# A change to a kernel

A Trainium2 kernel in raw Bass. Each change is traced through the code before it is run; then its result is given, and at the end why.

## The inputs

From the reference program:

~~~python
D_MODEL = 1024
BATCH = 1
SEQ = 512
DEPTH = 2
GRID_W = 64
CTX_LEN = 256
MIX_WIDTH = D_MODEL
F_GROUPS = 4
F_CH = MIX_WIDTH // 2 // F_GROUPS
F_WIDTH = F_GROUPS * F_CH
H_DIFF = 4
DH = MIX_WIDTH // 2 // H_DIFF // 2
DV = 2 * DH
QK_WIDTH = H_DIFF * 2 * DH
ATT_WIDTH = H_DIFF * DV
F0 = 0
Q0 = F0 + F_WIDTH
K0 = Q0 + QK_WIDTH
V0 = K0 + QK_WIDTH
G0 = V0 + ATT_WIDTH
EVEN_IN = G0 + MIX_WIDTH
CONV_WIDTH = MIX_WIDTH
CONV_K = 3
ODD_IN = 4 * CONV_WIDTH
N_EVEN = (DEPTH + 1) // 2
N_ODD = DEPTH // 2
ROPE_BASE = 10000.0
Q_BLOCK = 128
EPS = 1e-6
ATTN_SCALE = DH ** -0.5
HEAD_DIM = 64
A_HEADS = 8
A_KV = 2
B_HEADS = 8
B_KV = 2
C_HEADS = 16
D_FF = 2816
WINDOW = 128
NA_KH = 8
NA_KW = 16
ROPE_THETA = 10000.0
EVEN_IN_2 = (A_HEADS + 2 * A_KV + B_HEADS + 2 * B_KV) * HEAD_DIM
EVEN_OUT = (A_HEADS + B_HEADS) * HEAD_DIM
ODD_IN_2 = 3 * C_HEADS * HEAD_DIM
ODD_OUT = C_HEADS * HEAD_DIM
NEG_INF = -1e30
_drawn_inputs = setup_inputs
def setup_inputs(seed=0):
    out = dict(first_inputs(seed))
    for name, value in second_inputs(seed + 1).items():
        if name != "x":
            out[name + "_2"] = value
    return out
def setup_inputs(seed=0):
    import zlib
    import numpy as np
    out = dict(_drawn_inputs(seed))
    spreads = {}
    factors = {'even_q_norm': 8.0,
     'even_k_norm': 8.0,
     'even_lambda_q1': 8.0,
     'even_subln': 6.927,
     'mix_norm_2': 2.692,
     'a_q_norm_2': 8.0,
     'a_k_norm_2': 8.0,
     'b_sink_2': 64.0,
     'c_rel_bias_2': 7.107}
    for name, (base, spread) in spreads.items():
        noise = np.random.default_rng([zlib.crc32(name.encode()), seed]).standard_normal(out[name].shape)
        drawn = base * np.exp(spread * noise) if base else spread * noise
        out[name] = __import__('jax').numpy.asarray(drawn.astype(out[name].dtype))
    for name, factor in factors.items():
        out[name] = (out[name] * factor).astype(out[name].dtype)
    return out
~~~

## The kernel

This version passes the check below. Parts that the changes do not touch are left out, as marked.

~~~python
import math
from contextlib import ExitStack
import concourse.bass as bass
from concourse import mybir
import numpy as np
P = 128
F32 = mybir.dt.float32
F32R = mybir.dt.float32r
ALU = mybir.AluOpType
ACT = mybir.ActivationFunctionType
AX = mybir.AxisListType
D = 1024
# ... lines 13 to 15 left out
DH = 64
# ... lines 17 to 21 left out
KT = D // P
# ... lines 23 to 26 left out
EPS = 1e-6
# ... lines 28 to 44 left out
for _name, _n in [("cv", 16), ("norm_g", 16), ("ada_b", 48), ("ffn1_g", 16), ("mix_g", 16),
                  ("ffn2_g", 16), ("final_g", 8), ("conv_w", 24), ("q_g", 1), ("k_g", 1), ("aq_g", 1),
# ... lines 47 to 50 left out
SCALE = DH ** -0.5
CALLS = []
# ... lines 53 to 64 left out
def calls_before(c, what):
    return sum(1 for x in CALLS[:c] if (x[2] is not None if what == "norm" else x[4]))
# ... lines 67 to 69 left out
def build(nc, wstream, vecs, lams, xt, ctxt, cmat, rope, dft, wmask, nmask, nbias, out):
    with ExitStack() as ctx:
        def sb(name, shape, dt=F32):
            return ctx.enter_context(nc.sbuf_tensor(name, shape, dt))
        def sem(name):
            return ctx.enter_context(nc.semaphore(name))
# ... lines 76 to 82 left out
        rt = sb("rt", [P, 4, TOK])
        tb = sb("tb", [P, 8, TOK])
# ... lines 85 to 89 left out
        pb = ctx.enter_context(nc.psum_tensor("pb", [P, 8, 512], F32))
        ident, ones, bones, rot_axial, rot_1d = (mat[:, i, :] for i in range(5))
        sq = [nb[:, 0, :], nb[:, 1, :]]
        acc, sd, rstd = nb[:, 2, :], nb[:, 3, :], nb[:, 4, :]
        def area(off, a, b):
            return ar[:, off:off + a * b].rearrange("p (a b) -> p a b", a=a)
        def vcol(name, i=0):
            return vec[:, VEC[name] + i:VEC[name] + i + 1]
        HA = [area(0, KT, KEYS), area(KT * KEYS, KT, KEYS)]
        DFTN = [[area(14336 + 4096 * m + 2048 * s, 4, TOK) for s in range(2)] for m in range(2)]
        FAB = [[area(22528 + 2048 * b + 1024 * s, 4, 256) for s in range(2)] for b in range(2)]
# ... lines 101 to 105 left out
        PTA = [[area(3072 * b + 1536 * s, 6, 2 * P) for s in range(2)] for b in range(2)]
        YA = [area(6144 + 4096 * s, KT, TOK) for s in range(2)]
        H = [area(4096 * s, KT, TOK) for s in range(2)]
# ... lines 109 to 114 left out
        E_PT = [[area(4096 * b + 2048 * s, 4, TOK) for s in range(2)] for b in range(2)]
        Y2 = [area(22528 + 4096 * s, KT, TOK) for s in range(2)]
        O_VY = [area(8192 + 4608 * s, 9, TOK) for s in range(2)]
        O_QK = [[[area(17408 + 2048 * b + 1024 * w + 512 * s, 1, TOK)[:, 0, :] for s in range(2)]
                 for w in range(2)] for b in range(2)]
        O_PT = [[area(21504 + 4096 * side + 2048 * s, 4, TOK) for s in range(2)] for side in range(2)]
        O_P = [tb[:, :, :].rearrange("p a b -> p (a b)")[:, 3 * P * i:3 * P * (i + 1)] for i in range(10)]
        def bias_buffer(hp):
            if hp % 2:
                return nb[:, 0:2, :].rearrange("p a b -> p (a b)")[:, 0:6 * P]
            return rt[:, 2:4, :].rearrange("p a b -> p (a b)")[:, 2 * P:8 * P]
# ... lines 126 to 137 left out
        s_raw = [sem(f"raw_loaded{i}") for i in range(RAW)]
        s_hi = sem("w_hi_split")
        s_still = sem("still_zero")
        s_split = sem("w_split")
        s_group = sem("groups_multiplied")
        s_ada = sem("ada_groups_multiplied")
        s_ev = sem("banks_evacuated")
        s_ld = {n: sem("loaded_" + n) for n in ("vec", "mat", "x", "ctx", "rope", "dft", "dftc", "x2", "wmask", "lams",
                                                 "nmask")}
        s_nb = [sem(f"loaded_bias{b}") for b in range(2)]
        s_dve = sem("dve_chain")
        s_csil = sem("c_silu")
        s_par = sem("params_ready")
        s_dft_hi, s_dft_lo = sem("dft_hi"), sem("dft_lo")
        s_fu_hi = sem("fourier_u_hi")
        s_f1, s_f2 = sem("fourier_step1"), sem("fourier_step2")
        s_fab_hi, s_fab_lo = sem("fourier_ab_hi"), sem("fourier_ab_lo")
        s_fo = sem("fourier_out")
        s_qsq, s_qss, s_qrot = sem("qk_square"), sem("qk_sums"), sem("qk_rotated")
        s_qrs, s_qm, s_qhi, s_qlo = sem("qk_rstd"), sem("qk_done"), sem("qk_hi"), sem("qk_lo")
        s_qcx = sem("k_ctx_evacuated")
        s_qgain = sem("qk_gained")
        s_vhi, s_vlo, s_vt = sem("v_hi"), sem("v_lo"), sem("v_turned")
        s_row = sem("modulation_rows")
        s_turned = sem("modulation_turned")
        s_czero = sem("c_windows_zeroed")
        s_cwin = sem("c_window_written")
# ... lines 165 to 170 stand in the diff
        ct = {n: sem("attn3_" + n) for n in ("s", "mx", "e", "p", "t", "hi", "lo", "o", "yhi", "ylo", "qk_hi", "bm", "r")}
        ht = {n: sem("conv_" + n) for n in ("s", "yhi", "ylo")}
        ft = {n: sem("ffn_" + n) for n in ("s", "a", "ahi", "alo")}
        NORMS = ["n0", "n0c", "n1", "n2", "n3", "n4", "n5", "n6", "n7", "n8"]
        ns = {n: sem(f"norm_{n}") for n in ("sq", "acc", "ss", "ln", "rs", "t", "hi", "lo")}
        s_out = sem("stored")
        TILE0, tiles = {}, 0
        for name, n in [("gate_in", 8), ("fourier", 4), ("k", 4), ("q", 4), ("v", 4), ("even_out", 8),
                        ("odd_in", 32), ("odd_out", 8), ("ffn0", 52), ("even2", 12), ("even2_out", 8),
                        ("ffn1", 52), ("ffn2", 52), ("odd2_v", 8), ("odd2_qk", 16), ("odd2_out", 8),
                        ("ffn3", 52)]:
            TILE0[name] = tiles
            tiles += n
# ... lines 184 to 190 stand in the diff
                    return 1
                return 0 if (what == "t" and k in LATER) else KT
            return sum(of(k) for k in NORMS[:NORMS.index(norm)])
        block = ctx.enter_context(nc.Block())
        def xtile(m):
            return x[:, m, :] if isinstance(m, int) else x[:, bass.ds(m, 1), :].rearrange("p o n -> p (o n)")
        def tile(a, m):
            return a[:, m, :] if isinstance(m, int) else a[:, bass.ds(m, 1), :].rearrange("p o n -> p (o n)")
        def by_column(ap):
            return ap.rearrange("p (r c) -> p c r", c=GRID_W)
        def col_order(ap):
            return ap.rearrange("p (c r) -> p c r", r=ROWS)
        @block.sync
        def _(sp):
# ... lines 205 to 213 left out
            for n, (seg, groups) in enumerate(SEGMENTS):
# ... lines 215 to 224 left out
                elif groups > RAW:
# ... lines 226 to 230 left out
        def _(pool):
            pool.memset(still[:, :], 0.0).then_inc(s_still, 1)
            pool.wait_ge(s_still, 1)
            def split(g, n, t=0, guard=True):
# ... lines 235 to 238 left out
                pool.tensor_tensor(still[:, 0:1], still[:, 1:2], still[:, 2:3], ALU.add)
                pool.tensor_scalar(w_hi[:, n % SPLIT, :], raw[:, j, :], 1.0, 1.0, ALU.mult, ALU.mult)\
# ... lines 241 to 244 left out
            masks = rt[:, 0:3, :].rearrange("p a b -> p (a b)")
            def bias_mask(w):
# ... lines 247 to 253 left out
                for side in range(2):
                    b0 = 3 * P * side + first
                    pool.tensor_tensor(O_P[2 * (w % 5) + side][:, 0:n], bias_buffer(hp)[:, b0:b0 + n],
                                       masks[:, at_mask:at_mask + n], ALU.add).then_inc(ct["bm"], 1)
            for seg, groups in SEGMENTS:
# ... lines 259 to 261 left out
                if seg == "even_out":
                    for u in range(16):
                        p = pbuf(u)[:, 0:KEYS]
                        pool.wait_ge(at["r"], u + 1)
                        pool.tensor_scalar(p, p, tiny[:, 24 + 2 * (u % 2):25 + 2 * (u % 2)], 1.0, ALU.mult, ALU.mult)\
# ... lines 267 to 277 left out
                if seg == "even2_out":
                    split(g0, n0)
                    for w in range(32):
# ... lines 281 to 284 left out
                        for side in range(2):
                            p = tb[:, P_ROWS[w % 3][side], 0:n]
                            pool.tensor_scalar(p, p, tiny[:, 40 + 2 * (w % 4) + side:41 + 2 * (w % 4) + side], 1.0,
                                               ALU.mult, ALU.mult).then_inc(bt["p"], 1)
# ... lines 289 to 291 left out
                if seg == "odd2_qk":
                    pool.wait_ge(s_ld["nmask"], 16)
                    pool.wait_ge(ns["lo"], norm0("n6", "lo") + KT)
# ... lines 295 to 309 left out
        def _(pe):
            def arrived(n, t=0):
                pe.wait_ge(s_split, t + (n + 1))
            def bank_free(tile_no, t=0):
                if not (isinstance(t, int) and tile_no + t < 4):
                    pe.wait_ge(s_ev, t + (tile_no - 3))
# ... lines 316 to 341 left out
            def sum_squares(norm, bank=7, n=TOK):
                pe.wait_ge(ns["acc"], norm0(norm, "acc") + KT)
                pe.matmul(pb[:, bank, 0:n], ones, acc[:, 0:n], start=True, stop=True).then_inc(ns["ss"], 1)
            def h_ready(norm, part="lo"):
                return lambda k: pe.wait_ge(ns[part], norm0(norm, part) + k + 1)
            pe.wait_ge(s_csil, 1)
            for i in range(COUNT["ada0"]):
                if i == 8:
                    pe.wait_ge(s_ld["mat"], 16)
                    sum_squares("n0")
                if i == 12:
                    sum_squares("n0c", 6, CTX)
# ... lines 354 to 386 left out
            def fourier1(g):
                pe.wait_ge(s_ev, TILE0["fourier"] + g + 1)
# ... lines 389 to 398 left out
            def fourier2(g):
# ... lines 400 to 402 left out
                else:
                    pe.wait_ge(ns["rs"], norm0("n0c", "rs") + 1)
# ... lines 405 to 419 left out
            def qk_extra(c):
                _, _, gain, _, roped, n = CALLS[c]
                if gain is not None:
                    pe.wait_ge(s_qsq, calls_before(c, "norm") + 1)
                    pe.matmul(pb[:, 6 if n == TOK else 5, 0:n], bones, sq[n != TOK][:, 0:n],
                              start=True, stop=True).then_inc(s_qss, 1)
                if roped:
                    pe.wait_ge(s_qgain, calls_before(c, "rope") + 1)
                    r = rot_axial if gain is not None else rot_1d
                    pe.matmul(pb[:, 7, :], r, tb[:, 0, :], start=True, stop=True).then_inc(s_qrot, 1)
            pe.wait_ge(s_fo, 4)
            for m in range(4):
# ... lines 432 to 435 left out
                pe.wait_ge(s_ev, TILE0["k"] + m - 1 if m >= 2 else TILE0["k"])
# ... lines 437 to 457 left out
            pe.wait_ge(s_ev, TILE0["v"])
            pe.wait_ge(s_qrs, 16)
# ... lines 460 to 485 left out
            def turn_a(u):
                pe.wait_ge(at["p"], u + 1)
                for half in range(2):
                    if u >= 1:
                        pe.wait_ge(at["lo"], 2 * (u - 1) + half + 1)
                    elif half == 0:
                        pe.wait_ge(s_ev, TILE0["even_out"])
# ... lines 493 to 523 left out
            for u in range(21):
# ... lines 525 to 530 left out
                if u == 0:
                    pe.wait_ge(s_ev, TILE0["even_out"])
# ... lines 533 to 559 left out
            sum_squares("n1")
# ... lines 561 to 572 left out
            def ffn(name):
                n0, t0, norm, i = SPL0[name], TILE0[name], FFN_X[name], FFN_NUM[name]
                for j in range(4):
                    bank_free(t0 + j)
                    group(j, n0 + j, lambda b, k: H[b][:, k, :], h_ready(norm) if j == 0 else None,
                          middle=(lambda: sum_squares(norm)) if j == 1 else None)
                with pe.Fori(1, JT // 2) as t:
                    for j in range(4):
                        bank_free(t0 + j, t * 4)
                        group(j, n0 + j, lambda b, k: H[b][:, k, :], None, t * 4)
                with pe.Fori(0, 2) as t:
                    for m in range(4):
                        bank_free(t0 + 44 + m, t * 4)
                        for c in range(3):
                            pe.wait_ge(ft["alo"], JT * i + min(8 * c + 8, JT))
                            group(m, n0 + 44 + 3 * m + c, lambda b, k: A_FFN[b][:, k, :], None, t * 12,
                                  kn=min(8, JT - 8 * c), k0=8 * c, first=(c == 0), last=(c == 2))
                if FFN_NEXT[name] not in LATER:
                    sum_squares(FFN_NEXT[name])
            ffn("ffn0")
# ... lines 593 to 598 stand in the diff
                      middle=extras)
            for m in range(11):
                even2_tile(m)
            def turn_v(i):
                pe.wait_ge(s_ev, TILE0["even2"] + 11 + i)
                for t in range(4):
                    mm = pe.transpose(pb[:, V_BANKS[i], t * P:(t + 1) * P], tb[:, 6 + i, t * P:(t + 1) * P], ident)
                mm.then_inc(s_vt, 1)
            def pair_b(w):
                return w // 16, (w % 16) // 4, w % 4
            def scores_b(w):
                g, i, j = pair_b(w)
                if w >= 2:
                    pe.wait_ge(bt["e"], 2 * (w - 2) + 2)
                lo, hi = (0, 4) if g == 0 else (chunks_of(j)[0], chunks_of(j)[-1] + 1)
# ... lines 614 to 649 left out
            pe.wait_ge(s_ev, TILE0["even2"] + 10)
# ... lines 651 to 676 left out
            for half in range(2):
                pe.wait_ge(s_ev, TILE0["odd2_v"])
                for i in range(4):
                    n = SPL0["odd2_v"] + 4 * half + i
                    arrived(n)
                    for kk in range(2):
                        k = 2 * i + kk
                        if half == 0:
                            pe.wait_ge(ns["lo"], norm0("n6", "lo") + k + 1)
# ... lines 686 to 691 left out
            def scores_c(w):
# ... lines 693 to 695 left out
                pe.wait_ge(s_ev, TILE0["odd2_qk"] + 2 * hp + 2)
# ... lines 697 to 728 left out
            def qk_piece(n):
                m, piece = divmod(n, 4)
                if piece == 0:
                    pe.wait_ge(s_ev, TILE0["odd2_qk"] + (m - 1 if m > 1 else -4))
# ... lines 733 to 758 left out
        def _(act):
# ... lines 760 to 763 left out
            def norm_square(norm, k, src, n=TOK):
                if k >= 2:
                    act.wait_ge(ns["acc"], norm0(norm, "acc") + k - 1)
                act.activation(sq[k % 2][:, 0:n], src, ACT.Square).then_inc(ns["sq"], 1)
            def norm_rstd(norm, bank=7, n=TOK, dst=rstd):
                act.wait_ge(ns["ss"], norm0(norm, "ss") + 1)
                if norm == "n0c":
                    act.wait_ge(ns["rs"], norm0(norm, "rs"))
                act.activation(sd[:, 0:n], pb[:, bank, 0:n], ACT.Ln, scale=1.0 / D, bias=eps_col)\
                    .then_inc(ns["ln"], 1)
                act.wait_ge(ns["ln"], norm0(norm, "ln") + 1)
                act.activation(dst[:, 0:n], sd[:, 0:n], ACT.Exp, scale=-0.5).then_inc(ns["rs"], 1)
            def norm_hi(norm, k, dst, t_in, shift=None):
                act.wait_ge(ns["t"], norm0(norm, "t") + k + 1)
                if shift is None:
                    act.activation(dst, t_in, ACT.Copy).then_inc(ns["hi"], 1)
                else:
                    act.activation(dst, t_in, ACT.Identity, bias=shift).then_inc(ns["hi"], 1)
# ... lines 782 to 794 left out
            act.wait_ge(ns["ss"], norm0("n0", "ss") + 1)
# ... lines 796 to 799 left out
            norm_rstd("n0")
            norm_rstd("n0c", 6, CTX, sq[0])
# ... lines 802 to 807 left out
            act.dma_start(rt[:, :, :], rope).then_inc(s_ld["rope"], 16)
            act.wait_ge(ns["lo"], norm0("n0c", "lo") + 8)
            act.dma_start(nb[:, 0, 0:256], dft[:, 4096:4352]).then_inc(s_ld["dftc"], 16)
            act.dma_start(tb[:, :, :].rearrange("p a b -> p (a b)"), dft[:, 0:4096]).then_inc(s_ld["dft"], 16)
            for m in range(8):
                act.wait_ge(s_group, SPL0["gate_in"] + m + 1)
                act.activation(x[:, m, :], pb[:, m % 4, :], ACT.Silu).then_inc(s_ev, 1)
# ... lines 815 to 823 left out
                if m < 4:
                    act.wait_ge(s_group, SPL0["fourier"] + m + 1)
                    if m >= 2:
                        act.wait_ge(s_f1, 2 * (m - 1))
                    act.activation(FU[m % 2][0], pb[:, m % 4, :], ACT.Copy).then_inc(s_fu_hi, 1)
                if 1 <= m < 5:
                    g = m - 1
                    for half in range(2):
                        act.wait_ge(s_f1, 2 * g + half + 1)
                        if g >= 2:
                            act.wait_ge(s_f2, g - 1)
                        act.activation(FAB[g % 2][0][:, 2 * half:2 * half + 2, :].rearrange("p a b -> p (a b)"),
                                       pb[:, 4 + half, :], ACT.Copy).then_inc(s_fab_hi, 1)
            def qk_square(c, bank):
                n = CALLS[c][5]
# ... lines 839 to 848 stand in the diff
                act.activation(dst, tb[:, 4, 0:n], ACT.Copy).then_inc(s_qhi, 1)
            act.wait_ge(s_f2, 4)
            act.dma_start(tb[:, 7, 0:256], lams).then_inc(s_ld["lams"], 16)
            for m in range(4):
                act.wait_ge(s_group, SPL0["k"] + m + 1)
                qk_square(2 * m, m % 4)
                qk_square(2 * m + 1, (m + 2) % 4)
                qk_rest(2 * m, KA[0][:, m, 0:TOK])
                qk_rest(2 * m + 1, KA[0][:, m, TOK:KEYS])
            for m in range(4):
                act.wait_ge(s_group, SPL0["q"] + m + 1)
                qk_square(8 + m, m % 4)
                qk_rest(8 + m, QA[0][:, m, :])
            for t in (4, 5, 0, 1, 2, 3):
                act.wait_ge(s_group, SPL0["v"] + 4)
# ... lines 864 to 866 left out
            for u in range(23):
# ... lines 868 to 874 left out
                if u >= 9 and u % 4 == 1:
                    h = (u - 9) // 4
                    act.wait_ge(at["oss"], h + 1)
                    act.activation(nb[:, 2, :], pb[:, 2, :], ACT.Ln, scale=1.0 / P, bias=eps_col)\
# ... lines 879 to 901 left out
                                       ACT.Exp, bias=tiny[:, 16 + 2 * (u % 2) + m:17 + 2 * (u % 2) + m],
                                       accum_out=tiny[:, 20 + 2 * (u % 2) + m:21 + 2 * (u % 2) + m])\
                            .then_inc(at["e"], 1)
                if 1 <= u < 5:
                    act.activation(YA[0][:, u - 1, :], x[:, u - 1, :], ACT.Copy).then_inc(at["yhi"], 1)
            act.wait_ge(at["ylo"], 8)
            act.dma_start(x[:, :, :], xt).then_inc(s_ld["x2"], 16)
            def next_norm(norm, m, evacuated):
                act.wait_ge(s_ev, evacuated)
                if norm in LATER:
                    gain, i = LATER[norm]
                    scale = vec[:, VEC[gain] + i + m:VEC[gain] + i + m + 1] if isinstance(m, int) else \
                        vec[:, bass.ds(m + (VEC[gain] + i), 1)]
                    act.activation(tile(H[0], m), xtile(m), ACT.Copy, scale=scale).then_inc(ns["hi"], 1)
            def tail(norm, tile0):
# ... lines 917 to 923 stand in the diff
                    dst, src = H[0][:, k, :], tb[:, k % 2, :]
                    if permute:
                        dst, src = col_order(dst), by_column(src)
                    if shift is None:
                        act.activation(dst, src, ACT.Copy).then_inc(ns["hi"], 1)
                    else:
                        act.activation(dst, src, ACT.Identity, bias=par[:, shift + k:shift + k + 1])\
                            .then_inc(ns["hi"], 1)
            tail("n1", TILE0["even_out"])
            hi_tiles("n1", 56)
            with act.Fori(0, 8) as t:
                act.wait_ge(s_group, t * 4 + (SPL0["odd_in"] + 4))
                act.activation(tb[:, 3, :], pb[:, 3, :], ACT.Silu).then_inc(ht["s"], 1)
                act.wait_ge(s_ev, t * 4 + (TILE0["odd_in"] + 4))
                act.activation(tile(YO[0], t), tb[:, 6, :], ACT.Copy).then_inc(ht["yhi"], 1)
            act.preload_act_table_set(LN_EXP)
            tail("n2", TILE0["odd_out"])
            def ffn(name):
                t0, i, nxt = TILE0[name], FFN_NUM[name], FFN_NEXT[name]
                with act.Fori(0, JT // 2) as t:
                    for j in range(2):
                        act.wait_ge(s_ev, t * 4 + (t0 + 2 * j + 1))
                        act.activation(tb[:, 2 + j, :], tb[:, j, :], ACT.Silu).then_inc(ft["s"], 1)
                        act.wait_ge(ft["a"], t * 2 + (JT * i + j + 1))
                        act.activation(tile(A_FFN[0], t * 2 + j), tb[:, 6 + j, :], ACT.Copy)\
                            .then_inc(ft["ahi"], 1)
# ... lines 950 to 956 stand in the diff
            c = 12
            for m in range(10):
                act.wait_ge(s_group, SPL0["even2"] + m + 1)
# ... lines 960 to 965 stand in the diff
            def v_hi(i):
                act.wait_ge(s_vt, i + 1)
                act.wait_ge(s_zero, 2 * (i + 1))
                for side in range(2):
                    cols = slice(64 * side, 64 * side + 64)
                    act.activation(E_VP[i][0][:, side, :, cols],
                                   pb[:, V_BANKS[i], :].rearrange("p (k c) -> p k c", k=4)[:, :, cols], ACT.Copy)\
                        .then_inc(s_vhi, 1)
            for w in range(32 + 5):
                if w >= 8 and w % 4 == 0:
                    head = (w - 8) // 4
                    act.wait_ge(bt["o"], 2 * head + 2)
                    act.activation(Y2[0][:, head, :], pb[:, 2, :], ACT.Copy).then_inc(bt["yhi"], 1)
                if 2 <= w < 34:
# ... lines 980 to 990 left out
                if w < 32:
# ... lines 992 to 1001 left out
                    if g == 1:
                        for side in range(2):
                            h, col = 4 * side + (w % 16) // 4, 2 * (w % 4) + side
                            act.activation(tiny[:, 24 + col:25 + col], tiny[:, 8 + col:9 + col], ACT.Exp,
                                           bias=vcol("sink", h)).then_inc(bt["es"], 1)
                if w in (0, 2):
                    v_hi(w // 2)
            tail("n4", TILE0["even2_out"])
            act.dma_start(rt[:, 0:3, :].rearrange("p a b -> p (a b)")[:, 0:1280], nmask)\
# ... lines 1011 to 1013 left out
            hi_tiles("n6", permute=True)
# ... lines 1015 to 1072 left out
            tail("n7", TILE0["odd2_out"])
            ffn("ffn3")
            for k in range(KT):
                act.wait_ge(ns["t"], norm0("n8", "t") + k + 1)
# ... lines 1077 to 1079 left out
        def _(dve):
# ... lines 1081 to 1085 left out
            def norm_add(norm, k, n=TOK):
                dve.wait_ge(ns["sq"], norm0(norm, "sq") + k + 1)
                if k == 0:
                    dve.tensor_copy(acc[:, 0:n], sq[0][:, 0:n]).then_inc(ns["acc"], 1)
                else:
                    dve.wait_ge(ns["acc"], norm0(norm, "acc") + k)
                    dve.tensor_tensor(acc[:, 0:n], acc[:, 0:n], sq[k % 2][:, 0:n], ALU.add)\
                        .then_inc(ns["acc"], 1)
            link(dve.memset(tiny[:, 0:1], EPS))
# ... lines 1095 to 1099 left out
            dve.wait_ge(ns["ss"], norm0("n0", "ss") + 1)
# ... lines 1101 to 1107 left out
            for which in range(2):
                link(dve.tensor_tensor(by_chunk(par[:, 32 + 8 * which:40 + 8 * which]), both[:, which, 0:2],
                                       by_chunk(vec[:, ada_b:ada_b + 8]), ALU.add))
                link(dve.tensor_tensor(by_chunk(par[:, 16 + 8 * which:24 + 8 * which]), both[:, which, 2:4],
                                       by_chunk(vec[:, ada_b + 8:ada_b + 16]), ALU.add))
                ins = dve.scalar_tensor_tensor(par[:, 16 + 8 * which:24 + 8 * which],
                                               par[:, 16 + 8 * which:24 + 8 * which], 1.0,
                                               vec[:, norm_g:norm_g + 8], ALU.add, ALU.mult)
            ins.then_inc(s_par, 1)
            dve.wait_ge(s_par, 1)
            def norm_now(norm, k, src, rs, scale, t_buf):
                if k >= 2:
                    dve.wait_ge(ns["lo"], norm0(norm, "lo") + k - 1)
                dve.scalar_tensor_tensor(t_buf, src, scale, rs, ALU.mult, ALU.mult).then_inc(ns["t"], 1)
            def norm_lo(norm, k, dst_lo, dst_hi, t_buf, shift=None):
                dve.wait_ge(ns["hi"], norm0(norm, "hi") + k + 1)
                if shift is None:
                    dve.wait_ge(ns["t"], norm0(norm, "t") + k + 1)
                    dve.tensor_tensor(dst_lo, t_buf, dst_hi, ALU.subtract).then_inc(ns["lo"], 1)
                else:
                    dve.wait_ge(ns["t"], norm0(norm, "t") + k + 1)
                    dve.scalar_tensor_tensor(dst_lo, t_buf, shift, dst_hi, ALU.add, ALU.subtract)\
                        .then_inc(ns["lo"], 1)
            dve.wait_ge(ns["rs"], norm0("n0", "rs") + 1)
# ... lines 1132 to 1138 left out
            dve.wait_ge(ns["rs"], norm0("n0c", "rs") + 1)
# ... lines 1140 to 1154 left out
            for m in range(6):
                if m < 4:
                    dve.wait_ge(s_fu_hi, m + 1)
                    if m == 0:
                        dve.wait_ge(s_ev, TILE0["fourier"])
                    dve.tensor_tensor(FU[m % 2][1], pb[:, m % 4, :], FU[m % 2][0].bitcast(F32), ALU.subtract)\
                        .then_inc(s_ev, 1)
                if 1 <= m < 5:
                    g = m - 1
                    for half in range(2):
                        dve.wait_ge(s_fab_hi, 2 * g + half + 1)
                        dst = [FAB[g % 2][s][:, 2 * half:2 * half + 2, :].rearrange("p a b -> p (a b)")
                               for s in range(2)]
                        dve.tensor_tensor(dst[1], pb[:, 4 + half, :], dst[0].bitcast(F32), ALU.subtract)\
                            .then_inc(s_fab_lo, 1)
                if m >= 2:
                    g = m - 2
                    dve.wait_ge(s_f2, g + 1)
                    dve.tensor_tensor(x[:, g, :], pb[:, 6, :], x[:, g, :], ALU.mult).then_inc(s_fo, 1)
            def qk_gain(c, bank):
                _, _, gain, scale, roped, n = CALLS[c]
                if gain is not None:
                    dve.wait_ge(s_qsq, calls_before(c, "norm") + 1)
                    scale = vcol(gain)
                ins = dve.tensor_scalar(tb[:, 0 if n == TOK else 5, 0:n], pb[:, bank, 0:n], scale, None, ALU.mult)
                if not roped:
                    ins.then_inc(s_qcx, 1)
                    return
                ins.then_inc(s_qgain, 1)
                if c == 0:
# ... lines 1185 to 1192 stand in the diff
                    table = 0 if gain is not None else 2
                    dve.wait_ge(s_qrot, calls_before(c, "rope") + 1)
                    link(dve.tensor_tensor(tb[:, 2, :], pb[:, 7, :], rt[:, table + 1, :], ALU.mult))
                    if gain is not None:
                        link(dve.tensor_tensor(tb[:, 3, :], tb[:, 1, :], tb[:, 2, :], ALU.add))
                        last = tb[:, 3, :]
                if c > 0:
                    dve.wait_ge(s_qlo, c)
                if gain is not None:
                    dve.wait_ge(s_qrs, 2 * calls_before(c, "norm") + 2)
                    dve.scalar_tensor_tensor(tb[:, 4, 0:n], last, scale, nb[:, 4, 0:n], ALU.mult, ALU.mult)\
                        .then_inc(s_qm, 1)
                else:
                    dve.tensor_tensor(tb[:, 4, 0:n], tb[:, 1, :], tb[:, 2, :], ALU.add).then_inc(s_qm, 1)
# ... lines 1207 to 1216 left out
            for n, t in enumerate((4, 5, 0, 1, 2, 3)):
                dve.wait_ge(s_vhi, n + 1)
                dve.tensor_tensor(VA[1][:, t, :], pb[:, t, :], VA[0][:, t, :].bitcast(F32), ALU.subtract)\
                    .then_inc(s_ev if t < 4 else s_vlo, 1)
            for i in range(2):
# ... lines 1222 to 1224 left out
                dve.tensor_tensor_reduce(tb[:, 7, 256 + 64 * i:320 + 64 * i], tb[:, 7, a:a + 64], tb[:, 7, a + 64:a + 128],
                                         1.0, 0.0, ALU.mult, ALU.add, tiny[:, 2 + i:3 + i]).then_inc(s_lam, 1)
            dve.wait_ge(s_lam, 3)
            link(dve.tensor_tensor(tiny[:, 6:7], tiny[:, 5:6], tiny[:, 4:5], ALU.subtract))
            link(dve.tensor_scalar(tiny[:, 6:7], tiny[:, 6:7], -LAM_INIT, None, ALU.add))
            for u in range(23):
# ... lines 1231 to 1239 left out
                if u >= 9 and u % 4 == 1:
                    h = (u - 9) // 4
                    dve.wait_ge(at["ors"], h + 1)
                    link(dve.scalar_tensor_tensor(nb[:, 1, :], nb[:, 0, :], vcol("subln"), nb[:, 3, :],
                                                  ALU.mult, ALU.mult))
                    dve.scalar_tensor_tensor(nb[:, 4, :], nb[:, 1, :], 1.0 - LAM_INIT, x[:, 4 + h, :], ALU.mult,
                                             ALU.mult).then_inc(at["y"], 1)
                if 1 <= u < 17:
# ... lines 1248 to 1250 left out
                    dve.scalar_tensor_tensor(p[:, 0:KEYS], p[:, KEYS:2 * KEYS], tiny[:, 28 + v % 2:29 + v % 2],
                                             p[:, 0:KEYS], ALU.mult, ALU.add).then_inc(at["p"], 1)
# ... lines 1253 to 1257 left out
                if 2 <= u < 18:
                    v = u - 2
                    for half in range(2):
                        cols = slice((v % 2) * P, (v % 2) * P + P)
                        dst = [PTA[v // 2 % 2][part][:, 3 * half:3 * half + 3, cols] for part in range(2)]
                        dve.wait_ge(at["hi"], 2 * v + half + 1)
                        dve.tensor_tensor(dst[1], pb[:, 2 + half, 0:3 * P].rearrange("p (a b) -> p a b", a=3),
                                          dst[0].bitcast(F32), ALU.subtract).then_inc(at["lo"], 1)
                if u < 16:
# ... lines 1267 to 1269 left out
                    dve.tensor_tensor(tiny[:, 28 + u % 2:29 + u % 2], tiny[:, c + 1:c + 2], tiny[:, 6:7], ALU.mult)\
# ... lines 1271 to 1275 left out
                if u == 6:
                    dve.tensor_reduce(fold, ident.rearrange("p (c q) -> p q c", c=4)[:, 0:8, :], AX.X, ALU.add)\
                        .then_inc(s_fold, 1)
            dve.wait_ge(s_turned, 2)
            link(dve.tensor_tensor(by_chunk(par[:, 48:80]), pb[:, 3, 0:32].rearrange("p (q c) -> p c q", q=4),
                                   by_chunk(vec[:, ada_b + 16:ada_b + 48]), ALU.add))
            dve.scalar_tensor_tensor(par[:, 64:72], par[:, 64:72], 1.0,
                                     vec[:, VEC["norm_g"] + 8:VEC["norm_g"] + 16], ALU.add, ALU.mult)\
                .then_inc(s_par, 1)
            dve.wait_ge(s_par, 2)
            def update(norm, m, bank, scale, permute=False):
# ... lines 1287 to 1289 left out
                dve.scalar_tensor_tensor(xm, src, scale, xm, ALU.mult, ALU.add).then_inc(s_ev, 1)
            def tail(norm, seg, groups_per_tile, group0, tile0, scale, permute=False, bank0=0):
                for m in range(8):
# ... lines 1293 to 1296 left out
                    if norm in LATER:
                        gain, i = LATER[norm]
                        dve.wait_ge(ns["hi"], norm0(norm, "hi") + m + 1)
                        dve.wait_ge(s_ev, tile0 + m + 1)
                        dve.scalar_tensor_tensor(H[1][:, m, :], x[:, m, :], vcol(gain, i + m),
                                                 H[0][:, m, :].bitcast(F32), ALU.mult, ALU.subtract)\
                            .then_inc(ns["lo"], 1)
                    norm_add(norm, m)
            def norm_tiles(norm, scale, shift=None, permute=False):
                dve.wait_ge(ns["rs"], norm0(norm, "rs") + 1)
                for k in range(KT + 1):
                    if k < KT:
                        norm_now(norm, k, x[:, k, :], rstd, scale(k), tb[:, k % 2, :])
                    if k >= 1:
                        q = k - 1
                        lo, hi, t_in = H[1][:, q, :], H[0][:, q, :].bitcast(F32), tb[:, q % 2, :]
                        if permute:
                            lo, hi, t_in = col_order(lo), col_order(hi), by_column(t_in)
                        norm_lo(norm, q, lo, hi, t_in, None if shift is None else shift(q))
            tail("n1", "even_out", 1, SPL0["even_out"], TILE0["even_out"], lambda m: par[:, 48 + m:49 + m], bank0=4)
            norm_tiles("n1", lambda k: par[:, 64 + k:65 + k], lambda k: par[:, 56 + k:57 + k])
# ... lines 1318 to 1322 left out
            with dve.Fori(0, 8) as t:
# ... lines 1324 to 1330 left out
                dve.tensor_copy(tb[:, 0, :], pb[:, 0, :]).then_inc(s_ev, 1)
                dve.wait_ge(s_group, t * 4 + (n0 + 2))
                dve.wait_ge(s_ev, t * 4 + (t0 + 1))
                dve.tensor_tensor(padded[:, 1:TOK + 1], tb[:, 0, :], pb[:, 1, :], ALU.mult).then_inc(s_ev, 1)
                dve.wait_ge(s_ev, t * 4 + (t0 + 2))
                linked(1, dve.tensor_scalar(tb[:, 1, :], padded[:, 0:TOK], taps(0), None, ALU.mult))
                linked(2, dve.scalar_tensor_tensor(tb[:, 1, :], padded[:, 1:TOK + 1], taps(1), tb[:, 1, :],
                                                   ALU.mult, ALU.add))
                linked(3, dve.scalar_tensor_tensor(tb[:, 1, :], padded[:, 2:TOK + 2], taps(2), tb[:, 1, :],
                                                   ALU.mult, ALU.add))
                dve.wait_ge(s_group, t * 4 + (n0 + 3))
                dve.tensor_tensor(tb[:, 2, :], tb[:, 1, :], pb[:, 2, :], ALU.mult).then_inc(s_ev, 1)
                dve.wait_ge(ht["s"], t + 1)
                dve.wait_ge(s_ev, t * 4 + (t0 + 3))
                dve.tensor_tensor(tb[:, 6, :], tb[:, 2, :], tb[:, 3, :], ALU.mult).then_inc(s_ev, 1)
# ... lines 1346 to 1349 left out
            tail("n2", "odd_out", 1, SPL0["odd_out"], TILE0["odd_out"], lambda m: par[:, 72 + m:73 + m])
            def ffn(name):
                n0, t0, i = SPL0[name], TILE0[name], FFN_NUM[name]
                dve.wait_ge(ns["rs"], norm0(FFN_X[name], "rs") + 1)
                with dve.Fori(0, JT // 2) as t:
                    for j in range(2):
                        dve.wait_ge(s_group, t * 4 + (n0 + 2 * j + 1))
                        dve.tensor_tensor(tb[:, j, :], pb[:, 2 * j, :], rstd, ALU.mult).then_inc(s_ev, 1)
                        dve.wait_ge(s_group, t * 4 + (n0 + 2 * j + 2))
                        dve.tensor_tensor(tb[:, 4 + j, :], pb[:, 2 * j + 1, :], rstd, ALU.mult).then_inc(s_ev, 1)
                        dve.wait_ge(s_ev, t * 4 + (t0 + 2 * j + 2))
                        dve.wait_ge(ft["s"], t * 2 + (JT * i + j + 1))
                        dve.tensor_tensor(tb[:, 6 + j, :], tb[:, 2 + j, :], tb[:, 4 + j, :], ALU.mult)\
                            .then_inc(ft["a"], 1)
                        dve.wait_ge(ft["ahi"], t * 2 + (JT * i + j + 1))
                        dve.tensor_tensor(tile(A_FFN[1], t * 2 + j), tb[:, 6 + j, :],
                                          tile(A_FFN[0], t * 2 + j).bitcast(F32), ALU.subtract)\
# ... lines 1367 to 1382 stand in the diff
                    qk_gain(c, m % 4)
                    qk_done(c, TILE0["even2"] + m + 1, *dest[m])
                    c += 1
            def v_lo(i):
                dve.wait_ge(s_vhi, 6 + 2 * i + 2)
                for side in range(2):
                    cols = slice(64 * side, 64 * side + 64)
                    dve.tensor_tensor(E_VP[i][1][:, side, :, cols],
                                      pb[:, V_BANKS[i], :].rearrange("p (k c) -> p k c", k=4)[:, :, cols],
                                      E_VP[i][0][:, side, :, cols].bitcast(F32), ALU.subtract).then_inc(s_vlo, 1)
            wm = nb[:, 1, 0:3 * P]
            minus_sink = tiny[:, 48:56].rearrange("p (s i) -> p s i", s=2)
            link(dve.tensor_scalar(tiny[:, 48:56], vec[:, VEC["sink"]:VEC["sink"] + 8], -1.0, None, ALU.mult))
            def reciprocals(v):
                c = 2 * (v % 4)
                dve.wait_ge(bt["e"], 2 * v + 2)
                total = tiny[:, 16 + c:18 + c]
                if v >= 16:
                    dve.wait_ge(bt["es"], 2 * (v - 16) + 2)
                    b = 36 + 2 * (v % 2)
                    link(dve.tensor_tensor(tiny[:, b:b + 2], total, tiny[:, 24 + c:26 + c], ALU.add))
                    total = tiny[:, b:b + 2]
                dve.reciprocal(tiny[:, 40 + c:42 + c], total).then_inc(bt["r"], 1)
            for w in range(32 + 5):
                if 1 <= w < 33 and w != 2:
                    reciprocals(w - 1)
                if w < 32:
# ... lines 1410 to 1415 left out
                    else:
# ... lines 1417 to 1422 left out
                        for side in range(2):
                            link(dve.tensor_tensor_reduce(tb[:, P_ROWS[w % 3][side], 0:n],
                                                          pb[:, S_BANKS[w % 2][side], 0:n], wm[:, first:first + n],
                                                          1.0, -3.0e38, ALU.add, ALU.max,
                                                          tiny[:, b + side:b + side + 1]))
                        dve.scalar_tensor_tensor(tiny[:, 8 + c:10 + c], tiny[:, b:b + 2], -1.0, minus_sink[:, :, i],
                                                 ALU.mult, ALU.min).then_inc(bt["mx"], 1)
# ... lines 1430 to 1440 left out
                if 2 <= w < 34:
# ... lines 1442 to 1444 left out
                    for side in range(2):
                        n = 2 * v + side
                        dst = [E_PT[side][part][:, c0:c0 + cs, j * P:(j + 1) * P] for part in range(2)]
                        dve.wait_ge(bt["hi"], n + 1)
                        dve.tensor_tensor(dst[1], pb[:, T_BANKS[n % 3], 0:cs * P].rearrange("p (a b) -> p a b", a=cs),
                                          dst[0].bitcast(F32), ALU.subtract).then_inc(bt["lo"], 1)
            tail("n4", "even2_out", 1, SPL0["even2_out"], TILE0["even2_out"], lambda m: 1.0)
            ffn("ffn1")
            ffn("ffn2")
            norm_tiles("n6", lambda k: vcol("mix_g", 8 + k), permute=True)
            for half in range(2):
                for t in range(4):
                    dve.wait_ge(s_vhi, 10 + 4 * half + t + 1)
                    dst = [O_VY[s][:, 4 * half + 1:4 * half + 5, t * P:(t + 1) * P] for s in range(2)]
                    dve.tensor_tensor(dst[1], pb[:, 4 * half + t, :].rearrange("p (a b) -> p a b", a=4),
                                      dst[0].bitcast(F32), ALU.subtract).then_inc(s_ev, 1)
            def qk_lo(m):
                i, w = divmod(m, 2)
                dve.wait_ge(ct["qk_hi"], m + 1)
                dve.scalar_tensor_tensor(O_QK[i % 2][w][1], pb[:, m % 2, :], SCALE if w == 0 else 1.0,
                                         O_QK[i % 2][w][0].bitcast(F32), ALU.mult, ALU.subtract)\
                    .then_inc(s_ev, 1)
            qk_lo(0)
            qk_lo(1)
            for w in range(32 + 5):
# ... lines 1470 to 1479 left out
                if w < 32:
# ... lines 1481 to 1484 left out
                    for side in range(2):
                        p = O_P[2 * (w % 5) + side][:, 0:n]
                        link(dve.tensor_tensor_reduce(p, pb[:, C_BANKS[side], 0:n], p, 1.0, -3.0e38, ALU.add,
                                                      ALU.max, tiny[:, b + side:b + side + 1]))
                    dve.tensor_scalar(tiny[:, 8 + c:10 + c], tiny[:, b:b + 2], -1.0, None, ALU.mult)\
                        .then_inc(ct["mx"], 1)
                if 2 <= w < 34:
# ... lines 1492 to 1494 left out
                    for side in range(2):
                        dst = [O_PT[side][part][:, c0:c0 + cs, j * P:(j + 1) * P] for part in range(2)]
                        n = 2 * v + side
                        dve.wait_ge(ct["hi"], n + 1)
                        dve.tensor_tensor(dst[1], pb[:, CT_BANKS[n % 3], 0:cs * P].rearrange("p (a b) -> p a b", a=cs),
                                          dst[0].bitcast(F32), ALU.subtract).then_inc(ct["lo"], 1)
# ... lines 1501 to 1504 left out
            tail("n7", "odd2_out", 1, SPL0["odd2_out"], TILE0["odd2_out"], lambda m: 1.0, permute=True)
            ffn("ffn3")
            dve.wait_ge(ns["rs"], norm0("n8", "rs") + 1)
            for k in range(KT):
                dve.scalar_tensor_tensor(x[:, k, :], x[:, k, :], vcol("final_g", k), rstd, ALU.mult, ALU.mult)\
                    .then_inc(ns["t"], 1)
def constants():
    f = np.float32
    ident, ones = np.eye(P, dtype=f), np.ones((P, P), f)
    head = np.kron(np.eye(2, dtype=f), np.ones((DH, DH), f))
# ... lines 1515 to 1524 left out
    half = DH // 2
    inv_a = (f(10000.0) ** (-np.arange(0, half, 2, dtype=f) / f(half))).astype(f)
    inv_1 = (f(10000.0) ** (-np.arange(0, DH, 2, dtype=f) / f(DH))).astype(f)
    feat = np.arange(P) % DH
# ... lines 1529 to 1535 left out
    norm = 1.0 / math.sqrt(TOK * P)
# ... lines 1537 to 1547 left out
def kernel(**inputs):
# ... lines 1549 to 1571 left out
    parts["odd_in"] = weave(*(feature(o[:, D * i:D * i + D]) for i in (1, 2, 0, 3)))
# ... lines 1573 to 1577 left out
    paired = np.concatenate([np.r_[i * DH:(i + 1) * DH, (4 + i) * DH:(5 + i) * DH] for i in range(4)])
# ... lines 1579 to 1624 left out
    return np.ascontiguousarray(got.transpose(2, 1, 0).reshape(1, TOK, D))
~~~

## The check

Each version is built for the chip and then run in the instruction-level simulator with its race detector on. The run must end, and the outputs must be finite and agree with the reference within bounds. A version can fail by a data race, a semaphore race, a deadlock, NaN or inf, wrong values, a read of memory that it has not written, or a refusal by the build. The simulator fills memory that was never written with NaN and refuses most reads of bytes that still belong to an earlier tile.

## Change 1, to the kernel above

~~~diff
--- before.py
+++ after.py
@@ -165,6 +165,7 @@
         s_fold = sem("fold_matrix_written")
         s_zero = sem("band_corners_zeroed")
         s_lam = sem("lambda_exp")
+        s_eps, s_qms, s_table = sem("n3_eps_row"), sem("qk_means"), sem("tables_scaled")
         at = {n: sem("attn_" + n) for n in ("s", "mx", "e", "r", "p0", "p", "t", "hi", "lo", "o", "ob", "osq", "oss",
                                             "oln", "ors", "y", "yhi", "ylo")}
         bt = {n: sem("attn2_" + n) for n in ("s", "mx", "e", "es", "r", "p", "t", "hi", "lo", "o", "yhi", "ylo")}
@@ -184,7 +185,7 @@
         FFN_X = {"ffn0": "n2", "ffn1": "n4", "ffn2": "n5", "ffn3": "n7"}
         FFN_NEXT = {"ffn0": "n3", "ffn1": "n5", "ffn2": "n6", "ffn3": "n8"}
         FFN_NUM = {"ffn0": 0, "ffn1": 1, "ffn2": 2, "ffn3": 3}
-        LATER = {"n2": ("ffn1_g", 0), "n4": ("ffn2_g", 0), "n5": ("ffn1_g", 8), "n7": ("ffn2_g", 8)}
+        LATER = {"n2": ("ffn1_g", 0), "n3": ("mix_g", 0), "n4": ("ffn2_g", 0), "n5": ("ffn1_g", 8), "n7": ("ffn2_g", 8)}
         def norm0(norm, what):
             def of(k):
                 if what in ("ss", "ln", "rs"):
@@ -593,6 +594,8 @@
             def even2_tile(m):
                 bank_free(TILE0["even2"] + m)
                 def extras():
+                    if m == 1:
+                        sum_squares("n3", 5)
                     if 1 <= m <= 10:
                         qk_extra(12 + m - 1)
                 group(m % 4, SPL0["even2"] + m, lambda b, k: H[b][:, k, :], h_ready("n3") if m == 0 else None,
@@ -839,10 +842,14 @@
                 act.activation(sq[n != TOK][:, 0:n], pb[:, bank, 0:n], ACT.Square).then_inc(s_qsq, 1)
             def qk_rest(c, dst):
                 _, _, gain, _, roped, n = CALLS[c]
-                if gain is not None:
+                if gain is not None and c >= 12:
+                    act.wait_ge(s_qms, c - 12 + 1)
+                    act.activation(sd, sd, ACT.Ln).then_inc(s_qrs, 1)
+                elif gain is not None:
                     act.wait_ge(s_qss, calls_before(c, "norm") + 1)
                     act.activation(sd[:, 0:n], pb[:, 6 if n == TOK else 5, 0:n], ACT.Ln, scale=1.0 / DH, bias=eps_col)\
                         .then_inc(s_qrs, 1)
+                if gain is not None:
                     act.wait_ge(s_qrs, 2 * calls_before(c, "norm") + 1)
                     act.activation(nb[:, 4, 0:n], sd[:, 0:n], ACT.Exp, scale=-0.5).then_inc(s_qrs, 1)
                 act.wait_ge(s_qm, c + 1)
@@ -917,7 +924,8 @@
                 for m in range(8):
                     next_norm(norm, m, tile0 + m + 1)
                     norm_square(norm, m, x[:, m, :])
-                norm_rstd(norm)
+                if norm != "n3":
+                    norm_rstd(norm)
             def hi_tiles(norm, shift=None, permute=False):
                 for k in range(KT):
                     act.wait_ge(ns["t"], norm0(norm, "t") + k + 1)
@@ -950,7 +958,6 @@
                 act.preload_act_table_set(LN_EXP)
                 tail(nxt, t0 + 44)
             ffn("ffn0")
-            hi_tiles("n3")
             dest = {0: E_Q[0][0][:, 0, :], 1: E_Q[0][0][:, 1, :], 2: E_Q[0][0][:, 2, :], 3: E_Q[0][0][:, 3, :],
                     4: E_K[0][0], 5: E_K[1][0], 6: E_Q[1][0][:, 0, :], 7: E_Q[1][0][:, 1, :],
                     8: E_Q[1][0][:, 2, :], 9: E_Q[1][0][:, 3, :]}
@@ -960,6 +967,9 @@
                 if CALLS[c][2] is not None:
                     qk_square(c, m % 4)
                 qk_rest(c, dest[m])
+                if m == 0:
+                    act.wait_ge(s_eps, 1)
+                    norm_rstd("n3", 5, dst=acc)
                 c += 1
             wm = nb[:, 1, 0:3 * P]
             act.dma_start(wm, wmask).then_inc(s_ld["wmask"], 16)
@@ -1185,8 +1195,21 @@
                     dve.wait_ge(s_ld["rope"], 16)
                 dve.scalar_tensor_tensor(tb[:, 1, :], pb[:, bank, :], scale, rt[:, 0 if gain is not None else 2, :],
                                          ALU.mult, ALU.mult).then_inc(s_ev, 1)
+            def qk_mean(c):
+                if c == 12:
+                    dve.wait_ge(ns["ss"], norm0("n3", "ss") + 1)
+                    dve.tensor_scalar(tb[:, 5, :], pb[:, 5, :], EPS / D, EPS * EPS, ALU.mult, ALU.add)\
+                        .then_inc(s_eps, 1)
+                    dve.wait_ge(s_eps, 1)
+                else:
+                    dve.wait_ge(s_qrs, 2 * calls_before(c, "norm"))
+                    dve.wait_ge(ns["rs"], norm0("n3", "rs") + 1)
+                dve.wait_ge(s_qss, calls_before(c, "norm") + 1)
+                dve.scalar_tensor_tensor(sd, pb[:, 6, :], 1.0 / DH, tb[:, 5, :], ALU.mult, ALU.add).then_inc(s_qms, 1)
             def qk_done(c, evacuated, hi, lo):
                 _, _, gain, scale, roped, n = CALLS[c]
+                if c >= 12 and gain is not None:
+                    qk_mean(c)
                 dve.wait_ge(s_qcx if n == CTX else s_ev, evacuated)
                 last = tb[:, 0 if n == TOK else 5, 0:n]
                 if roped:
@@ -1367,16 +1390,21 @@
                             .then_inc(ft["alo"], 1)
                 tail(FFN_NEXT[name], name, 3, n0 + 44, t0 + 44, lambda m: 0.5)
             ffn("ffn0")
-            norm_tiles("n3", lambda k: vcol("mix_g", k))
             dest = {m: [E_Q[0][s][:, m, :] for s in range(2)] for m in range(4)}
             dest.update({4: E_K[0], 5: E_K[1]})
             dest.update({6 + m: [E_Q[1][s][:, m, :] for s in range(2)] for m in range(4)})
             def v_copy(i):
                 dve.wait_ge(s_group, SPL0["even2"] + 11 + i)
-                dve.tensor_copy(tb[:, 6 + i, :], pb[:, 2 + i, :]).then_inc(s_ev, 1)
+                dve.tensor_tensor(tb[:, 6 + i, :], pb[:, 2 + i, :], acc, ALU.mult).then_inc(s_ev, 1)
             c = 12
             for m in range(11):
                 dve.wait_ge(s_group, SPL0["even2"] + m + 1)
+                if m == 2:
+                    dve.wait_ge(ns["rs"], norm0("n3", "rs") + 1)
+                    for table in (2, 3):
+                        dve.tensor_tensor(rt[:, table, :], rt[:, table, :], acc, ALU.mult).then_inc(s_table, 1)
+                if m == 5:
+                    dve.wait_ge(s_table, 2)
                 if m == 10:
                     v_copy(0)
                 else:
~~~

### Trace

1. Hunks in order.
   - New semaphores `s_eps`, `s_qms`, `s_table`.
   - `LATER` gains `"n3": ("mix_g", 0)`, which alters the ffn0 tails and `norm0(..., "t")`.
   - PE: `sum_squares("n3", 5)` (bank 5) inside even2 tile 1.
   - ACT `qk_rest`: for gained calls c >= 12, Ln in place on `sd` after `s_qms`.
   - ACT `tail`: no `norm_rstd` for n3.
   - ACT: `hi_tiles("n3")` removed; `norm_rstd("n3", 5, dst=acc)` after m = 0.
   - DVE: `qk_mean` added (bank 5, bank 6, `tb` row 5, `sd`), called from `qk_done`.
   - DVE: `norm_tiles("n3")` removed; `v_copy` multiplies by `acc`; `rt` rows 2 and 3 are scaled at m = 2.

2. Arithmetic. H now holds x·g without the token factor r, so each even2 product is q' = q/r.
   - For a normed head, q·(mean q² + eps)^-1/2 equals q'·(mean q'² + eps/r²)^-1/2, and eps/r² = eps·(ss/D + eps). The code forms `EPS / D` times bank 5 plus `EPS * EPS`, then adds `1.0 / DH` times bank 6. These match.
   - For m = 5..9, with no gain, both rope products use rows 2 and 3 (`table = 0 if gain is not None else 2`), now multiplied by r. The rotation is linear per token, so the result is right.
   - v is multiplied by `acc` = r. Every consumer is covered.

3. Norm counters. With n3 in `LATER`, its "t" count becomes 0, and nothing increments `ns["t"]` for n3 any more. "hi" and "lo" stay at 8, from `next_norm` and the DVE tail. "ss", "ln" and "rs" stay at 1. Later thresholds go through `norm0` on every engine, so they move together. PE's `if FFN_NEXT[name] not in LATER` drops the old n3 sum, and the new one replaces it once.

4. H written during the ffn0 tail: could PE still be reading H as the ffn0 input? `next_norm` waits on `s_ev` for tile 44+m. That eviction follows groups issued after all of the gate groups, and the skill's TensorE page says matmuls complete in program order. `lo` waits on `hi`, and `h_ready("n3")` waits on `lo`.

5. Removed waits. The old `norm_rstd` held ACT until all n3 sums were done. Now ACT goes from the tail straight to `qk_square(12, 0)`, which writes `sq[0]`.
   - Tile 6 of n3 also lies in `sq[0]`. ACT's last explicit wait, at k = 7, is acc >= base + 6, which covers tiles 0..5 only. Can `norm_add(6)` still be reading?
   - ACT waits for `s_group` even2 + 1. Group 0 needs `ns["lo"]` of tile 7, and DVE issues that `lo` after `norm_add(6)`.
   - The skill's PSUM page calls the VectorE queue strict FIFO. The passing code's parameter loop likewise lets the final `ins.then_inc(s_par, 1)` stand for the which = 0 instruction before it. `norm_add(6)` has thus finished before `lo(7)` reports.
   - `norm_add(7)` may still be running, but it reads `sq[1]` and `acc`, which `qk_square(12)` does not write.

6. Bank 5. PE writes it once `ns["acc"]` is full. DVE waits for "ss", reads the bank and increments `s_eps`. ACT reads it only after `act.wait_ge(s_eps, 1)`, so the two readers do not meet. Group tiles of even2 use banks 0 to 3, and the extras use 6 and 7. A later user of bank 5 comes after the first v eviction; DVE has waited for n3 "rs" by m = 1, so both readers are done before that.

7. `sd`, first trips.
   - c = 12: the former reader was the n2 Exp, and DVE waited for n2 "rs" before ffn0. DVE writes `sd` and `s_qms` = 1. ACT runs Ln (`s_qrs`), waits, then runs Exp into `nb` row 4.
   - ACT then waits for `s_qm` 13, which DVE gives after waiting for that Exp. Only then does `norm_rstd("n3")` rewrite `sd`.
   - c = 13: DVE waits for the previous Exp through `s_qrs` and for n3 "rs", then writes `sd`.
   - c = 16: the last normed call, `s_qms` = 5 against a wait of 16 - 12 + 1 = 5. The `CALLS` rows are left out; the five `dest` entries E_Q[0] and E_K[0] coming first fit the normed side.

8. Bank 6 and `sq[0]` on repeat. ACT no longer waits on `s_qss`, so may `qk_square(13)` overwrite `sq[0]` under the bones matmul? `s_qms` follows DVE's own `s_qss` wait, and ACT waits on `s_qms`. PE rewrites bank 6 only after `s_qsq` from that square, which is after DVE's read in `qk_mean(12)`.

9. `acc` and `tb` row 5. ACT's Exp into `acc` follows "ss", hence PE's read. Readers are the table products and `v_copy`, all on DVE after "rs". The next printed writer is DVE's n4 `norm_add`. Row 5 of `tb` is also, among other things, a context row for `n != TOK` calls and an ffn0 buffer that DVE both wrote and read. `s_eps` is waited on before it is used as an input.

10. Tables. Rows 2 and 3 are scaled on DVE at m = 2 and `s_table` is waited to 2 at m = 5, the first ungained call. The first m = 2 use is of rows 0 and 1. No earlier call follows the scaling.

11. Progress. DVE at c = 12 waits for "ss", from PE tile 1. That tile's `bank_free` needs `s_ev` at even2 - 2, already reached, and its sum needs only the finished tail. `qk_extra(12)` needs `s_qsq` and `s_qgain`, both issued before `qk_mean`. ACT's `norm_rstd` needs `s_eps` and "ss", both past. DVE at c = 13 needs "rs", which ACT gives after `s_qm` 13, already signalled. No cycle.

12. Legality. `qk_mean` has one PSUM tensor input per instruction, and so does `v_copy`. The Ln argument is a mean of squares plus a positive term, written before it is read.

13. Weighing. Every new access closes on a printed line. The riskiest is ACT's early rewrite of `sq[0]`, closed by PE's `h_ready("n3")` on `lo` of tile 7, which DVE issues behind `norm_add(6)`. A pass is the forecast, with a little doubt for the left-out `CALLS` rows.

Verdict before the run: it passes the check (chance of passing: 87 in 100).

### Result

The version passed the check. It also gave the right result on a Trainium2 chip.

## Why change 1 passed

A near version failed with a data race:

~~~text
PsumBankConflict: PSUM bank conflict (core 0): Activation READ(pb) and the earlier DVE READ(pb) both use PSUM bank 5, partitions 0-31, and nothing orders them: the earlier instruction is DVE instruction #504 and engine Activation is only synchronized with DVE instructions through #501.
[cut]
~~~

From that version to this one:

~~~diff
--- before.py
+++ after.py
@@ -967,7 +967,8 @@
                 if CALLS[c][2] is not None:
                     qk_square(c, m % 4)
+                qk_rest(c, dest[m])
                 if m == 0:
+                    act.wait_ge(s_eps, 1)
                     norm_rstd("n3", 5, dst=acc)
-                qk_rest(c, dest[m])
                 c += 1
             wm = nb[:, 1, 0:3 * P]
@@ -1200,8 +1201,8 @@
                     dve.tensor_scalar(tb[:, 5, :], pb[:, 5, :], EPS / D, EPS * EPS, ALU.mult, ALU.add)\
                         .then_inc(s_eps, 1)
-                    dve.wait_ge(ns["rs"], norm0("n3", "rs") + 1)
                     dve.wait_ge(s_eps, 1)
                 else:
                     dve.wait_ge(s_qrs, 2 * calls_before(c, "norm"))
+                    dve.wait_ge(ns["rs"], norm0("n3", "rs") + 1)
                 dve.wait_ge(s_qss, calls_before(c, "norm") + 1)
                 dve.scalar_tensor_tensor(sd, pb[:, 6, :], 1.0 / DH, tb[:, 5, :], ALU.mult, ALU.add).then_inc(s_qms, 1)
@@ -1400,4 +1401,5 @@
                 dve.wait_ge(s_group, SPL0["even2"] + m + 1)
                 if m == 2:
+                    dve.wait_ge(ns["rs"], norm0("n3", "rs") + 1)
                     for table in (2, 3):
                         dve.tensor_tensor(rt[:, table, :], rt[:, table, :], acc, ALU.mult).then_inc(s_table, 1)
~~~

The easiest place to break is PSUM bank 5. After `sum_squares("n3", 5)`, DVE reads it in `qk_mean(12)` (`dve.tensor_scalar(tb[:, 5, :], pb[:, 5, :], ...)`) and ACT reads it in `norm_rstd("n3", 5, dst=acc)`. Both wait on `ns["ss"]`, so PE's one increment releases both and does not order them.

The near version had just that: ACT called `norm_rstd` before `qk_rest` and without `act.wait_ge(s_eps, 1)`, while DVE's wait on `ns["rs"]` came after its bank read. The message names the rule: an Activation read and a DVE read of bank 5, unordered. DVE #504 is likely that `tensor_scalar`. The PSUM page also counts two engines reading one bank and quadrant as a collision.

Here `act.wait_ge(s_eps, 1)` puts ACT's read after DVE's. `qk_rest(12)` now comes first and gives the same order: the `s_qms` increment it waits for follows `dve.wait_ge(s_eps, 1)` on DVE.

The reorder reuses `sd`. ACT rewrites it only after `s_qm` 13, which follows call 12's Exp. DVE rewrites it for call 13 only after n3's "rs". That wait at m = 1 already covers the one repeated at m == 2.

The trace in hindsight. Step 6 decided it: it closes bank 5 with `act.wait_ge(s_eps, 1)`, the line the near version lacked. Step 7 rightly follows `sd` through the new order.

Step 13 is false in "Every new access closes on a printed line". Step 6 puts the later users of bank 5 after the first v eviction, which is not shown: `V_BANKS` and `S_BANKS` are left out, and PE's printed `pe.wait_ge(s_ev, TILE0["even2"] + 10)` counts only the ten q and k evictions, though these already lie past DVE's wait on "rs" at m = 1. The split of gained and ungained calls in steps 7 and 10 depends on the `CALLS` rows, also left out.

Step 13 ranks `sq[0]` as riskiest; the near run shows bank 5 was a real hazard. The pass finds no fault in those left-out places in the simulator; the separate chip run gave the right result.

To carry over. When a change makes ACT and DVE both read one PSUM bank after the same matmul, check for a wait that orders the two reads with each other, since waiting on the matmul alone leaves a bank conflict.
